# A change to a kernel

A Trainium2 kernel in raw Bass. Each change is traced through the code before it is run; then its result is given, and at the end why.

## The inputs

From the reference program:

~~~python
D_MODEL = 1024
BATCH = 1
SEQ = 512
DEPTH = 2
DEC_BATCH = 8
DEC_SEQ = 4
PAST_LEN = 4096
PAGE_SIZE = 128
D_MIX = D_MODEL
GROUP_WIDTH = D_MIX // 4
HEAD_DIM = 64
CONV_WIDTH = 4
EPS = 1e-6
SSD_WIDTH = GROUP_WIDTH
SSD_HEADS = SSD_WIDTH // HEAD_DIM
SSD_STATE = 64
SSD_GROUPS = 2
SSD_CONV_DIM = SSD_WIDTH + 2 * SSD_GROUPS * SSD_STATE
SSD_CHUNK = 64
RET_WIDTH = GROUP_WIDTH
RET_HEADS = RET_WIDTH // HEAD_DIM
RET_CHUNK = 64
ROPE_BASE = 10000.0
GLA_WIDTH = GROUP_WIDTH
GLA_HEADS = 4
GLA_KEY_WIDTH = GLA_WIDTH // 2
GLA_DK = GLA_KEY_WIDTH // GLA_HEADS
GLA_DV = GLA_WIDTH // GLA_HEADS
GLA_GATE_RANK = 16
GLA_GATE_TEMP = 16.0
GLA_CHUNK = 16
LRU_WIDTH = GROUP_WIDTH
LRU_BLOCKS = LRU_WIDTH // HEAD_DIM
LRU_BLOCK_DIM = HEAD_DIM
LRU_C = 8.0
D_FF = -(-8 * D_MODEL // (3 * 256)) * 256
IN_DIM = sum(IN_WIDTHS)
kernel_name = 'hybrid_parallel_heads_decode_step'
~~~

The reference program's inputs, by name, type and shape:

~~~text
x_prompt: float32 [1, 512, 1024]
x_sample: float32 [8, 4, 1024]
state_ssd_conv: float32 [2, 8, 3, 512]
state_ssd: float32 [2, 8, 4, 64, 64]
state_ret: float32 [2, 8, 4, 64, 64]
state_gla: float32 [2, 8, 4, 32, 64]
state_lru_conv: float32 [2, 8, 3, 256]
state_lru: float32 [2, 8, 256]
norm_mix: float32 [2, 1024]
w_in: float32 [2, 1024, 3092]
ssd_conv_w: float32 [2, 4, 512]
ssd_conv_b: float32 [2, 512]
ssd_dt_bias: float32 [2, 4]
ssd_a_log: float32 [2, 4]
ssd_d: float32 [2, 4]
ssd_norm: float32 [2, 256]
ret_norm: float32 [2, 256]
gla_w_gate2: float32 [2, 16, 128]
gla_b_gate: float32 [2, 128]
gla_norm: float32 [2, 256]
lru_conv_w: float32 [2, 4, 256]
lru_conv_b: float32 [2, 256]
lru_w_a: float32 [2, 4, 64, 64]
lru_b_a: float32 [2, 256]
lru_w_x: float32 [2, 4, 64, 64]
lru_b_x: float32 [2, 256]
lru_lambda: float32 [2, 256]
w_out: float32 [2, 1024, 1024]
norm_ffn: float32 [2, 1024]
w_gate: float32 [2, 1024, 2816]
w_up: float32 [2, 1024, 2816]
w_down: float32 [2, 2816, 1024]
norm_final: float32 [1024]
~~~

## The kernel

This version passes the check below. Parts that the changes do not touch are left out, as marked.

~~~python
from contextlib import ExitStack
import numpy as np
import concourse.bass as bass
from concourse import mybir
ALU = mybir.AluOpType
ACT = mybir.ActivationFunctionType
F32 = mybir.dt.float32
F32R = mybir.dt.float32r
P = 128
DM = 1024
KT = DM // P
DEPTH = 2
SEQ = 512
NSEQ = 8
SLEN = 4
NS = NSEQ * SLEN
TOK = SEQ + NS
HALF = TOK // 2
PITCH = 320
PAST = 4096
EPS = 1e-6
DFF = 2816
# ... lines 23 to 28 stand in the diff
CW = STREAM - 3
IN_UNITS = [("misc", None), ("xbc", 256), ("xbc", 384), ("xbc", 512), ("xbc", 640), ("lx", 2836), ("lx", 2964),
            ("gq", 1796), ("gk", 1924), ("gv", 2052), ("gv", 2180), ("rk", 1028), ("rk", 1156),
            ("rq", 772), ("rq", 900), ("rv", 1284), ("rv", 1412), ("z", 0), ("z", 128),
            ("ly", 2580), ("ly", 2708), ("gr", 2324), ("gr", 2452), ("rg", 1540), ("rg", 1668)]
# ... lines 34 to 37 left out
GROUP = KT
GROUPS = [(p, min(GROUP, FT - p)) for p in range(0, FT, GROUP)]
GROUP0 = [FFN0 + 2 * p + KT * g for g, (p, _) in enumerate(GROUPS)]
NUNIT = FFN0 + 2 * FT + KT * len(GROUPS)
NPLAIN = FFN0 + KT * len(GROUPS)
ALL = DEPTH * NUNIT
# ... lines 44 to 46 left out
def down_unit(g, m):
    return GROUP0[g] + 2 * GROUPS[g][1] + m
PLAIN = {u: u for u in range(FFN0)}
PLAIN |= {down_unit(g, m): FFN0 + KT * g + m for g in range(len(GROUPS)) for m in range(KT)}
DOWN_C = [2 * PLAIN[down_unit(g, 1)] + 1 for g in range(len(GROUPS))]
DOWN_A = [2 * PLAIN[down_unit(g, 2)] for g in range(len(GROUPS))]
BORROWED |= {q: 4 for q in DOWN_C}
BORROWED |= {q: (p + n) % 2 for q, (p, n) in zip(DOWN_A, GROUPS)}
RAWS = 4
RAW_PLACE = [layer * (NUNIT + 1) + u + (u >= FFN0) for layer in range(DEPTH) for u in range(NUNIT)]
RAW_SLOT = [place % RAWS for place in RAW_PLACE]
RAW_LOADS = [16 * RAW_SLOT[:n + 1].count(RAW_SLOT[n]) for n in range(ALL)]
def weight_order():
    order = [("unit", u) for u in range(FFN0)]
    for g, (first, n) in enumerate(GROUPS):
# ... lines 62 to 68 left out
        order += [("unit", down_unit(g, m)) for m in range(KT)]
# ... lines 70 to 73 left out
STEPS = [(layer, *name) for layer in range(DEPTH) for name in ORDER]
# ... lines 75 to 84 left out
    layer, kind, i = STEPS[j]
    if kind == "unit":
        if (layer, i) in ((0, 0), (0, 1)):
# ... lines 88 to 102 left out
    at, out = 0, {}
# ... lines 104 to 107 left out
CONST, NCONST = columns([
# ... lines 109 to 113 left out
    ("ret_decay", 512), ("centre", P), ("cos", TOK), ("sin", TOK), ("ret_q", 256)])
# ... lines 115 to 117 left out
PARAM, NPARAM = columns([
    ("norm_ffn", 8), ("norm_next", 8), ("ssd_conv_w", 16), ("ssd_conv_b", 4), ("lru_conv_w", 8),
# ... lines 120 to 165 left out
    def __init__(self, sem, per_layer, start=0):
        self.sem, self.per_layer, self.start = sem, per_layer, start
    def at(self, layer, n):
        return layer * self.per_layer + (self.start + n)
def trunk(nc, weights, params, consts, x, s_ssd, s_ret, s_gla, y, o_conv, o_ssd, o_ret, o_gla, o_lru,
          n_ssd, n_ret, n_gla):
    with ExitStack() as ctx:
        def sb(name, cols, dt=F32, parts=P):
            return ctx.enter_context(nc.sbuf_tensor(name, [parts, *cols], dt))
        def sem(name):
            return ctx.enter_context(nc.semaphore(name))
# ... lines 177 to 186 left out
        rs_bcast = sb("rs_bcast", [TOK])
# ... lines 188 to 221 left out
        sq = Vx[:, 1024:1024 + 2 * TOK].rearrange("p (t n) -> p t n", t=2)
# ... lines 223 to 253 left out
        misc = lru_0[0:64, 0, 0:TOK]
        lru_g, lru_a = (lru_0[:, 0, :], ct[:, 0, :]), (lru_0[:, 1, :], ct[:, 1, :])
        lru_m, lru_u = (lru_0[:, 2, :], cbuf[:, 0, :]), (lru_0[:, 3, :], cbuf[:, 1, :])
        for n, i in (("ssd", G_SSD), ("gla", G_GLA), ("lru", G_LRU)):
            gh[i], gl[i] = (sb(kind + n, [2, 2, PITCH], F32R)[:, :, :, 0:HALF] for kind in ("gh_", "gl_"))
        bank = [ctx.enter_context(nc.psum_tensor(f"bank{i}", [P, 512], F32)) for i in range(8)]
        dense, M = bank[0:3], bank[3:8]
        bank_a, bank_b, bank_c = M[0:2], M[2:4], M[4]
        first, second = slice(0, HALF), slice(HALF, TOK)
# ... lines 263 to 271 left out
        def par(layer, name, i=0, n=1):
            at, _ = PARAM[name]
            return pr[:, layer, at + i:at + i + n]
# ... lines 275 to 284 left out
        sum_made = signal("sum_made", 3 * FT)
# ... lines 286 to 292 left out
        h_new = signal("h_new", 2 * KT)
        h_squared = signal("h_squared", 2 * KT, KT)
# ... lines 295 to 301 left out
        rstd_done = signal("rstd_done", 2, 1)
        rs_spread = signal("rs_spread", 2, 1)
        p1_taken, u2_taken, u3_taken, a_taken, b_read, b_taken, c_taken = (
            signal(n, FT) for n in ("p1_taken", "u2_taken", "u3_taken", "a_taken", "b_read", "b_taken", "c_taken"))
        gate_out = signal("gate_out", FT)
        gate_silu = signal("gate_silu", FT)
        act_out = signal("act_out", FT)
        act_hi = signal("act_hi", FT)
        act_lo = signal("act_lo", FT)
# ... lines 311 to 321 left out
        TAIL = CW - SEQ
# ... lines 323 to 334 left out
        n_sq, n_mm, n_mean, n_root, n_rstd = (
            signal(n, 3) for n in ("n_sq", "n_mm", "n_mean", "n_root", "n_rstd"))
        n_spread = signal("n_spread", 6)
        n_used = signal("n_used", 6)
        cent_mm, cent_first, cent_second, cent_out = (
# ... lines 340 to 345 stand in the diff
            return row[:, 3 + SEQ:STREAM].rearrange("p (b l) -> p b l", b=NSEQ)[:, :, first:first + n]
        def dense_bank(layer, q):
            return (M[BORROWED[q]] if q in BORROWED else dense[(layer * (2 * NPLAIN) + q) % 3])[:, 0:HALF]
        def norm_banks(i):
            return (dense[2], dense[0], dense[1]) if i == 0 else (M[4], M[0], M[1])
# ... lines 351 to 354 left out
        def place(j):
            return slice(BLOCK0[j] % RING * BLOCK, (BLOCK0[j] % RING + WIDE[j]) * BLOCK)
# ... lines 357 to 367 left out
        def by_sequence(cols):
            return cols.rearrange("p (b l) -> p b l", b=NSEQ)
        block = ctx.enter_context(nc.Block())
        @block.sync
        def _(sp):
            def load(n):
                sp.dma_start(raw_cols(n), weights[n]).then_inc(raw_loaded[RAW_SLOT[n]], 16)
            load(0)
            for i in range(KT // 2):
                sp.dma_start(h[:, 2 * i:2 * i + 2, :], x[:, 2 * i:2 * i + 2, :]).then_inc(x_loaded[i], 16)
            sp.wait_ge(x_loaded[1], 16)
            load(1)
            sp.wait_ge(x_loaded[KT // 2 - 1], 16)
            load(2)
            sp.dma_start(S1[:, 0:NEXACT], consts[:, NCONST + KT:NCONST + KT + NEXACT]).then_inc(exact_loaded, 16)
            sp.wait_ge(lo_vector, 1)
            load(3)
            sp.dma_start(cs[:, 0:LATE], consts[:, 0:LATE]).then_inc(consts_loaded, 16)
            for n in range(4, ALL):
                before = max(i for i in range(n) if RAW_SLOT[i] == RAW_SLOT[n])
                layer, u = divmod(before, NUNIT)
                if u in PLAIN:
                    j = step(layer, "unit", u)
                    if LOW_BY[j] == FROM_HBM:
                        sp.wait_ge(hi_done, j + 1)
                    else:
                        sp.wait_ge(lo_pool if LOW_BY[j] == ON_POOL else lo_vector, LOWS[j])
                else:
                    p = next(p for p in range(FT) if u - gate_unit(p) in (0, 1))
                    sp.wait_ge(hi_done, step(layer, "P3" if u > gate_unit(p) else "P2", p) + 1)
                    sp.wait_ge(sum_made.sem, sum_made.at(layer, 3 * p + 3))
                load(n)
                if n == 9:
                    sp.dma_start(cs[:, LATE:], consts[:, LATE:CENTRE]).then_inc(late_consts_loaded, 16)
                if n % NUNIT == 9:
                    sp.dma_start(centre_tile[:], consts[:, CENTRE:ROTATION]).then_inc(late_consts_loaded, 16)
# ... lines 404 to 413 stand in the diff
            for j in range(2, len(STEPS)):
                layer, kind, i = STEPS[j]
                if (kind, i) == ("unit", 7):
                    pool.wait_ge(dense_done, layer * (2 * NPLAIN) + 2)
                    nc.gpsimd.dma_start(head_rows[:], consts[:, NCONST + KT + NEXACT:].rearrange("p (r c) -> p r c", r=2)).then_inc(head_rows_loaded, 16)
# ... lines 419 to 429 left out
        def _(act):
            a = nc.scalar.activation
            def hi_first(j):
                act.wait_ge(raw_loaded[j], 16)
                a(wh[:, place(j)], raw_cols(j), ACT.Copy).then_inc(hi_done, 1)
            def hi_block(j, negated_before=False):
# ... lines 436 to 443 left out
                if LOW_BY[j] == FROM_HBM and not negated_before:
                    a(wl[:, place(j)], whole, ACT.Copy, scale=-1.0).then_inc(negated, 1)
                a(wh[:, place(j)], whole, ACT.Copy).then_inc(hi_done, 1)
            def negate_after(j, ahead):
# ... lines 448 to 450 left out
                a(wl[:, place(ahead)], raw_cols(n, lo, width), ACT.Copy, scale=-1.0).then_inc(negated, 1)
            def hi_after(j, negated_before=False):
                layer, kind, i = STEPS[j]
                if kind == "unit":
                    act.wait_ge(dense_done, 2 * (layer * NPLAIN + PLAIN[i] + 1))
                else:
                    act.wait_ge(product_done, PRODUCTS[j])
# ... lines 458 to 466 stand in the diff
                    return
                a(xh[:, m], halves(h[:, m, :]), ACT.Copy, scale=gain(m)).then_inc(h_squared.sem, 1)
            def next_part(layer, m):
                k, gain = m // 2, par(layer, "norm_ffn", m)
                act.wait_ge(h_new.sem, h_new.at(layer, m + 1))
                if k:
                    act.wait_ge(x_summed.sem, x_summed.at(layer, 2 * k))
                if m % 2 == 0:
                    a(u2[:, 0, :], h[:, m, first], ACT.Copy, scale=gain)
                    a(xh[:, m, 0], h[:, m, first], ACT.Copy, scale=gain).then_inc(x_part.sem, 1)
                else:
                    a(u2[:, 1, :], h[:, m, second], ACT.Copy, scale=gain)
                    a(xh[:, m], halves(h[:, m, :]), ACT.Copy, scale=gain).then_inc(x_part.sem, 1)
                if m >= 3:
                    act.wait_ge(sq_added.sem, sq_added.at(layer, m - 2))
                a(sq[:, m % 2, :] if m else sq_sum[:], h[:, m, :], ACT.Square).then_inc(h_squared.sem, 1)
            def sums_hi(layer, k):
                act.wait_ge(x_summed.sem, x_summed.at(layer, 2 * k + 1))
                a(xh[:, 2 * k, 1], x_sum[:, 3, :], ACT.Copy).then_inc(x_sum_hi.sem, 1)
                act.wait_ge(x_summed.sem, x_summed.at(layer, 2 * k + 2))
                a(sxh[:, :, k, :], x_sum[:, 0:3, :], ACT.Copy).then_inc(x_sum_hi.sem, 1)
# ... lines 488 to 493 left out
            for m in range(KT):
                act.wait_ge(x_loaded[m // 2], 16)
                a(xh[:, m], halves(h[:, m, :]), ACT.Copy, scale=tz[:, 0, m:m + 1]).then_inc(x_rounded, 1)
            hi_first(1)
            for m in range(KT):
                if m >= 3:
                    act.wait_ge(sq_added.sem, m - 2)
                a(sq[:, m % 2, :] if m else sq_sum[:], h[:, m, :], ACT.Square).then_inc(h_squared.sem, 1)
            hi_first(2)
            for layer in range(DEPTH):
# ... lines 504 to 507 left out
            for layer in range(DEPTH):
                if layer == 0:
                    act.dma_start(pg[:], params[layer][:, GATES_AT:]).then_inc(gates_loaded.sem, 16)
                def dt(_=None):
                    act.wait_ge(params_loaded, 16 * DEPTH)
                    a(ssd_rate[:], par(layer, "a_log", 0, 5), ACT.Exp)
# ... lines 514 to 517 left out
                def silu_conv(t):
                    act.wait_ge(conv_done.sem, conv_done.at(layer, t + 1))
                    a(xbc[:, t, 0:SEQ], ct[:, t % 2, 0:SEQ], ACT.Silu)
                    a(by_sequence(xbc[:, t, SEQ:TOK]), samples(ct[:, t % 2, :], 0), ACT.Silu).then_inc(conv_silu.sem, 1)
# ... lines 522 to 525 left out
                def ssd_a_(c):
                    act.wait_ge(ssd_a.sem, ssd_a.at(layer, c + 1))
                    if c == SAMPLE:
# ... lines 529 to 534 left out
                    a(K[:, 0:P], M[1][:, 384:512], ACT.Copy).then_inc(ssd_k.sem, 1)
                def gla_copies(c):
                    act.wait_ge(gla_a.sem, gla_a.at(layer, c + 1))
                    a(V[:], M[1][:, 0:256], ACT.Copy)
                    a(K[:, 0:P], M[1][:, 256:384], ACT.Copy).then_inc(gla_kv.sem, 1)
                def gla_a_(c):
                    if c < SAMPLE:
# ... lines 542 to 544 left out
                def ret_a_(c):
                    if c < SAMPLE:
                        act.wait_ge(ret_a.sem, ret_a.at(layer, c + 1))
                        a(V[:], M[3][:, 256:512], ACT.Copy).then_inc(ret_v.sem, 1)
                def lru_gates(_=None):
                    for t in range(2):
                        act.wait_ge(lru_mm.sem, lru_mm.at(layer, t + 1))
                        for i, (out, bias) in enumerate(((lru_m, "lru_b_a"), (lru_g, "lru_b_x"))):
                            a(out[t][:, 0:SEQ], M[2 * t + i][:], ACT.Sigmoid, bias=par(layer, bias, t))
                            at = (2 * t + i) * TAIL
                            ins = a(out[t][:, SEQ:CW], M[4][:, at:at + TAIL], ACT.Sigmoid, bias=par(layer, bias, t))
# ... lines 556 to 599 left out
                def squares(src):
                    a(sq, src, ACT.Square).then_inc(n_sq.sem, 1)
                def high(i, g, t, src):
                    act.wait_ge(y_out.sem, y_out.at(layer, i + 1))
                    a(gh[g][:, t], halves(src), ACT.Copy).then_inc(y_hi.sem, 1)
# ... lines 605 to 614 left out
                def ret_squares(_=None):
                    act.wait_ge(cent_mm.sem, cent_mm.at(layer, 1))
                    a(sq[:, 1, 0:SEQ], M[1][:], ACT.Square).then_inc(cent_second.sem, 1)
# ... lines 618 to 620 left out
                    a(sq[:, :, SEQ:TOK], rv[:, :, SEQ:TOK], ACT.Square).then_inc(n_sq.sem, 1)
# ... lines 622 to 636 left out
                for s in range(2 * NIN):
# ... lines 638 to 651 left out
                    for name, *args in SLOTS.get(s, []):
                        if name in stages:
                            stages[name](*args)
                        if (name, *args) == ("ssd_b", SAMPLE):
# ... lines 656 to 663 left out
                        if (name, *args) == ("gla_b", SAMPLE):
# ... lines 665 to 668 left out
                        if (name, *args) == ("ret_b", SAMPLE):
# ... lines 670 to 673 left out
                if layer + 1 < DEPTH:
                    act.dma_start(pg[:], params[layer + 1][:, GATES_AT:]).then_inc(gates_loaded.sem, 16)
                def take_p1(p):
                    act.wait_ge(product_done, PRODUCTS[step(layer, "P1", p)])
                    act.wait_ge(c_taken.sem, c_taken.at(layer, p))
                    a(p1[:], bank_a[p % 2][:, 0:HALF], ACT.Copy).then_inc(p1_taken.sem, 1)
                def take_u2(p):
                    act.wait_ge(product_done, PRODUCTS[step(layer, "P6", p)])
                    if layer * FT + p >= 2:
                        act.wait_ge(b_taken.sem, b_taken.at(layer, p - 1))
                    a(u2[:, p % 2, :], bank_a[p % 2][:, 0:HALF], ACT.Copy).then_inc(u2_taken.sem, 1)
                def take_u3(p):
                    act.wait_ge(product_done, PRODUCTS[step(layer, "P7", p)])
                    act.wait_ge(b_read.sem, b_read.at(layer, p))
                    a(u3[:], bank_a[p % 2][:, 0:HALF], ACT.Copy).then_inc(u3_taken.sem, 1)
# ... lines 689 to 691 left out
                def act_high(p):
                    act.wait_ge(act_out.sem, act_out.at(layer, p + 1))
                    a(operand(p % GROUP)[0], halves(up[:]), ACT.Copy).then_inc(act_hi.sem, 1)
# ... lines 695 to 703 left out
                for g, (p0, n) in enumerate(GROUPS):
# ... lines 705 to 734 left out
                    hi_after(step(layer, "P3", p))
                    act_high(p)
                    for m in range(KT):
                        hi_after(step(layer, "unit", down_unit(g, m)))
# ... lines 739 to 744 stand in the diff
            v = nc.vector
            tt, ts, stt, copy = v.tensor_tensor, v.tensor_scalar, v.scalar_tensor_tensor, v.tensor_copy
            def rms_mean(layer, i):
                stat = norm_banks(i)[0]
                dve.wait_ge(stat_done.sem, stat_done.at(layer, i + 1))
                ts(rstd[:, 0:4], stat[:, 0:4], 1.0 / DM, EPS, ALU.mult, ALU.add)
                ts(rstd[0:NS, 4:5], stat[0:NS, 4:5], 1.0 / DM, EPS, ALU.mult, ALU.add).then_inc(mean_done.sem, 1)
            def rms_inverse(layer, i):
                dve.wait_ge(root_done.sem, root_done.at(layer, i + 1))
                v.reciprocal(rstd[:, 0:5], rstd[:, 0:5]).then_inc(rstd_done.sem, 1)
            def rms_copies(layer, i):
                _, prompt, sample = norm_banks(i)
                dve.wait_ge(rs_spread.sem, rs_spread.at(layer, i + 1))
                copy(rs_bcast[:, 0:SEQ], prompt[:])
                copy(rs_bcast[:, SEQ:TOK], sample[:, 0:NS])
                dve.drain()
            def rms_rstd(layer, i):
                rms_mean(layer, i)
                rms_inverse(layer, i)
                rms_copies(layer, i)
            def add_squares(m):
                if 0 < m < KT - 1:
                    dve.drain()
                    tt(sq_sum[:], sq_sum[:], sq[:, m % 2, :], ALU.add).then_inc(sq_added.sem, 1)
            def xl_tile(layer, i, m, gain):
                dve.wait_ge(h_squared.sem, h_squared.at(layer, i * KT + m + 1))
                if (layer, i) == (DEPTH - 1, 1):
                    return add_squares(m)
                stt(xl[:, m], halves(h[:, m, :]), gain, xh[:, m].bitcast(F32), ALU.mult,
                    ALU.subtract).then_inc(xl_done.sem, 1)
                add_squares(m)
# ... lines 776 to 783 left out
            for m in range(KT):
                dve.wait_ge(x_rounded, m + 1)
                stt(xl[:, m], halves(h[:, m, :]), tz[:, 0, m:m + 1], xh[:, m].bitcast(F32), ALU.mult,
# ... lines 787 to 789 left out
            for m in range(1, KT - 1):
                dve.wait_ge(h_squared.sem, m + 1)
                add_squares(m)
            dve.wait_ge(exact_loaded, 16)
            copy(cx[:], S1[:, 0:NEXACT]).then_inc(exact_done, 1)
            rms_rstd(0, -1)
            for layer in range(DEPTH):
                def take(u, half):
                    q = 2 * PLAIN[u] + half
                    dve.wait_ge(dense_done, layer * (2 * NPLAIN) + (q + 1))
                    return dense_bank(layer, q), slice(half * HALF, (half + 1) * HALF)
                def conv(t, half):
                    u, slot = 1 + t, t % 3
                    acc, cols = take(u, half)
                    row = cbuf[:, slot, :]
                    if half == 0:
                        if t == 0:
                            dve.wait_ge(params_loaded, 16 * DEPTH)
                        v.memset(row[:, 0:3], 0.0)
                        copy(samples(row, 0, 3), par(layer, "history", t * 24, 24).rearrange("p (b l) -> p b l", b=NSEQ))
                        tt(row[:, 3:3 + HALF], acc, rs_bcast[:, cols], ALU.mult).then_inc(dense_free.sem, 1)
                        return
                    n = SEQ - HALF
                    tt(row[:, 3 + HALF:3 + SEQ], acc[:, 0:n], rs_bcast[:, HALF:SEQ], ALU.mult)
                    tt(samples(row, 3), by_sequence(acc[:, n:HALF]), by_sequence(rs_bcast[:, SEQ:TOK]),
                       ALU.mult).then_inc(dense_free.sem, 1)
                    dve.drain()
                    copy(conv_out[:, t, 0:3], row[:, SEQ:SEQ + 3])
                    copy(conv_out[:, t, 3:27].rearrange("p (b l) -> p b l", b=NSEQ), samples(row, 4, 3))
                    if t < 4:
                        taps(t)
                def taps(t):
                    row = cbuf[:, t % 3, :]
                    w, b = ("ssd_conv_w", par(layer, "ssd_conv_b", t)) if t < 4 else ("lru_conv_w", par(layer, "lru_conv_b", t - 4))
# ... lines 824 to 826 left out
                    ts(out, row[:, 0:CW], par(layer, w, 4 * (t % 4)), b, ALU.mult, ALU.add)
                    for j in range(1, 4):
                        dve.drain()
                        ins = stt(out, row[:, j:j + CW], par(layer, w, 4 * (t % 4) + j), out, ALU.mult, ALU.add)
                    ins.then_inc(conv_done.sem, 1)
                def evacuate(u, half):
                    name = IN_UNITS[u][0]
                    if name in ("xbc", "lx"):
                        return conv(u - 1, half)
                    if half == 0 and name in ("z", "gr", "ly"):
                        dve.drain()
                    acc, cols = take(u, half)
# ... lines 839 to 851 left out
                    tt(dst, acc, rs_bcast[:, cols], ALU.mult).then_inc(dense_free.sem, 1)
# ... lines 853 to 916 left out
                def ssd_a_sample():
                    dve.wait_ge(ssd_a.sem, ssd_a.at(layer, SAMPLE + 1))
# ... lines 919 to 925 left out
                    dve.wait_ge(ssd_dx.sem, ssd_dx.at(layer, SAMPLE + 1))
# ... lines 927 to 967 left out
                def lru_scan(t):
# ... lines 969 to 972 left out
                    stt(lru_m[t][:, 0:CW], lru_m[t][:, 0:CW], 1.0, lru_u[t][:, 0:CW], ALU.add, ALU.mult).then_inc(lru_prod.sem, 1)
# ... lines 974 to 982 left out
                    copy(lru_last[:, t, 1:9].unsqueeze(2), samples(hl[:, t, :], 3, 1)).then_inc(lru_free.sem, 1)
# ... lines 984 to 1088 left out
                def ret_b_(c):
                    _, off, n = CH[c]
                    dve.wait_ge(ret_b.sem, ret_b.at(layer, c + 1))
                    if c == SAMPLE:
# ... lines 1093 to 1095 left out
                        for t in range(2):
                            cols = slice(512 * t, 512 * t + 512)
                            stt(S1[:, cols], S0[:, cols], cst("ret_last_s")[:, t:t + 1], M[t][:], ALU.mult, ALU.add)
                    else:
                        copy(rv[:, :, off:off + n], M[3][:, 0:256].rearrange("p (t i) -> p t i", t=2))
                        for t in range(2):
                            cols = slice(64 * t, 64 * t + 64)
                            if c == 0:
                                copy(S_ret[:, cols], M[0][:, cols])
                            else:
                                stt(S_ret[:, cols], S_ret[:, cols], cst("ret_last")[:, t:t + 1], M[0][:, cols],
# ... lines 1107 to 1120 left out
                def normed(buf, cols, gain, spread):
                    return stt(buf[:, cols], buf[:, cols], gain, spread, ALU.mult, ALU.mult)
# ... lines 1123 to 1125 left out
                prompt, sample = slice(0, SEQ), slice(SEQ, TOK)
                def gla_norm_(i):
                    dve.wait_ge(n_spread.sem, n_spread.at(layer, i + 1))
                    if i < 2:
                        ins = normed(gv[:, i, :], prompt, par(layer, "gla_norm", i), M[4][:])
                    else:
                        for t in range(2):
                            ins = normed(gv[:, t, :], sample, par(layer, "gla_norm", t), M[4][:, t * NS:(t + 1) * NS])
                    ins.then_inc(n_used.sem, 1)
                def ssd_norm_(i):
                    dve.wait_ge(n_spread.sem, n_spread.at(layer, 4 + i))
                    for t in range(2):
                        ins = normed(xbc[:, t, :], sample if i else prompt, par(layer, "ssd_norm", t),
# ... lines 1139 to 1148 left out
                def lru_out(t):
                    dve.wait_ge(gate_act.sem, gate_act.at(layer, 3 + t))
                    tt(tz[:, t, prompt], tz[:, t, prompt], hl[:, t, prompt], ALU.mult)
                    tt(by_sequence(tz[:, t, sample]), by_sequence(tz[:, t, sample]), samples(hl[:, t, :], 0),
                       ALU.mult).then_inc(y_out.sem, 1)
                    low(2 + t, G_LRU, t, tz[:, t, :])
                def centre(_=None):
                    dve.wait_ge(cent_mm.sem, cent_mm.at(layer, 1))
                    copy(rv[:, 0, prompt], M[0][:]).then_inc(cent_first.sem, 1)
                    copy(rv[:, :, sample], M[2][:, 0:2 * NS].rearrange("p (t n) -> p t n", t=2))
                    dve.drain().then_inc(cent_out.sem, 1)
                    dve.wait_ge(cent_second.sem, cent_second.at(layer, 1))
                    copy(rv[:, 1, prompt], M[1][:])
                def ret_norm_(_=None):
                    dve.wait_ge(n_spread.sem, n_spread.at(layer, 6))
                    for t in range(2):
                        normed(rv[:, t, :], prompt, par(layer, "ret_norm", t), M[t][:])
                        ins = normed(rv[:, t, :], sample, par(layer, "ret_norm", t), M[2][:, t * NS:(t + 1) * NS])
# ... lines 1167 to 1184 left out
                            stages[name](*args)
                    if s in (12, 13):
                        taps(s - 8)
                def add_to_h(u, m):
                    for half in range(2):
# ... lines 1190 to 1195 stand in the diff
                    dve.wait_ge(raw_loaded[RAW_SLOT[n + 1]], RAW_LOADS[n + 1])
                    dve.drain()
                    tt(wsum[:, 0:2 * BLOCK], raw_cols(n + 1), raw_cols(n, BLOCK), ALU.subtract).then_inc(sum_made.sem, 1)
                def second_sum(p):
# ... lines 1200 to 1210 left out
                def part_low(m):
                    dve.wait_ge(x_part.sem, x_part.at(layer, m + 1))
                    parts = slice(0, 1) if m % 2 == 0 else slice(0, 2)
                    stt(xl[:, m, parts], halves(h[:, m, :])[:, parts], par(layer, "norm_ffn", m), xh[:, m, parts].bitcast(F32), ALU.mult,
                        ALU.subtract).then_inc(x_ready.sem, 1)
                def x_sums(k):
                    even, odd = 2 * k, 2 * k + 1
                    dve.wait_ge(x_part.sem, x_part.at(layer, odd + 1))
                    stt(x_sum[:, 0, :], h[:, even, second], par(layer, "norm_ffn", even), u2[:, 1, :], ALU.mult, ALU.add)
                    dve.drain()
                    tt(x_sum[:, 3, :], x_sum[:, 0, :], u2[:, 0, :], ALU.subtract).then_inc(x_summed.sem, 1)
                    stt(x_sum[:, 1, :], h[:, even, second], neg_gain[:, even:even + 1], u2[:, 0, :], ALU.mult, ALU.add)
                    dve.drain()
                    stt(x_sum[:, 2, :], h[:, odd, first], par(layer, "norm_ffn", odd), x_sum[:, 3, :], ALU.mult,
# ... lines 1225 to 1230 left out
                ts(neg_gain[:], par(layer, "norm_ffn", 0, KT), -1.0, None, ALU.mult)
                for m in range(KT):
                    add_to_h(OUT0 + m, m)
                    dve.drain().then_inc(h_new.sem, 1)
                    if m > 1:
                        dve.wait_ge(h_squared.sem, h_squared.at(layer, m))
# ... lines 1237 to 1241 left out
                    else:
                        x_sums(m // 2)
                        if m == KT - 1:
                            rms_mean(layer, 0)
# ... lines 1246 to 1256 left out
                def gate_sum(p):
                    dve.wait_ge(product_done, PRODUCTS[step(layer, "P2", p)])
                    dve.wait_ge(p1_taken.sem, p1_taken.at(layer, p + 1))
                    tt(tz[:, p % 2, first], bank_c[:, 0:HALF], p1[:], ALU.add).then_inc(c_taken.sem, 1)
                    dve.drain()
                def gate_first(p):
                    tt(tz[:, p % 2, first], tz[:, p % 2, first], rs_bcast[:, first], ALU.mult)
                x_sums_low(KT // 2 - 1)
                rms_inverse(layer, 0)
# ... lines 1266 to 1268 left out
                rms_copies(layer, 0)
                def gate_second(p):
                    dve.wait_ge(product_done, PRODUCTS[step(layer, "P4", p)])
                    tt(tz[:, p % 2, second], bank_a[p % 2][:, 0:HALF], rs_bcast[:, second], ALU.mult).then_inc(a_taken.sem, 1)
                    dve.drain().then_inc(gate_out.sem, 1)
                def up_second(p):
                    dve.wait_ge(u3_taken.sem, u3_taken.at(layer, p + 1))
                    dve.drain()
                    tt(up[:, second], bank_b[p % 2][:, 0:HALF], u3[:], ALU.add).then_inc(b_read.sem, 1)
                def product(p):
                    dve.wait_ge(gate_silu.sem, gate_silu.at(layer, p + 1))
                    tt(tz[:, p % 2, :], tz[:, p % 2, :], rs_bcast[:], ALU.mult)
                    dve.wait_ge(product_done, PRODUCTS[step(layer, "P3", p)])
                    tt(up[:, first], bank_b[p % 2][:, 0:HALF], u2[:, p % 2, :], ALU.add).then_inc(b_taken.sem, 1)
# ... lines 1283 to 1288 left out
                for g, (p0, n) in enumerate(GROUPS):
# ... lines 1290 to 1312 left out
                            product_low(p - 1)
                        up_second(p)
                        if more:
                            sum_low("P7", p + 1)
                    gate_second(p)
# ... lines 1318 to 1328 stand in the diff
                        if m == 4:
                            second_sum(p + 1)
                            last_sum(p + 1)
                        if m == 5:
                            sum_low("P6", p + 1)
                            sum_low("P5", p + 1)
# ... lines 1335 to 1343 stand in the diff
            mm = nc.tensor.matmul
            def turn(out, src, n_in=P):
                return nc.tensor.transpose(out, src, exact("ident", n_in, 0, n_in).bitcast(F32))
            def spread(out, c):
                n = CH[c][2]
                return turn(out, rstd[0:n, c:c + 1].to_broadcast([n, P]), n)
            def square_sums(layer, i):
                pe.wait_ge(sq_added.sem, sq_added.at(layer, (i + 1) * (KT - 2)))
                stat = norm_banks(i)[0]
# ... lines 1353 to 1361 stand in the diff
            def spread_rstd(layer, i):
                pe.wait_ge(rstd_done.sem, rstd_done.at(layer, i + 1))
                _, prompt, sample = norm_banks(i)
                for c, off, n in CH:
                    ins = spread(sample[:, 0:n] if c == SAMPLE else prompt[:, off:off + n], c)
                ins.then_inc(rs_spread.sem, 1)
            for layer in range(DEPTH):
# ... lines 1369 to 1374 left out
                def unit_half(u, half, rhs, ks, before=None, steps=None):
                    q, j = 2 * PLAIN[u] + half, step(layer, "unit", u)
                    steps = range(len(ks)) if steps is None else steps
                    if steps[0] == 0:
                        if q not in BORROWED:
                            pe.wait_ge(dense_free.sem, dense_free.at(layer, q + 1 - 3))
                        if half == 0:
                            weights_ready(j)
                    bank_ = dense_bank(layer, q)
                    for i in steps:
                        if before is not None and half == 0:
# ... lines 1386 to 1388 left out
                        for pass_, (wt, xx) in enumerate(((wh, hi), (wh, lo), (wl, hi))):
                            ins = mm(bank_, wt[:, at:at + P], xx[:, half], start=(i == 0 and pass_ == 0),
# ... lines 1391 to 1393 left out
                def part(kind, k):
                    if kind == "P1":
                        return xh[:, 2 * k, 0], xl[:, 2 * k, 0]
                    if kind in ("P2", "P4"):
                        half = 0 if kind == "P2" else 1
                        return xh[:, 2 * k + 1, half], xl[:, 2 * k + 1, half]
# ... lines 1400 to 1403 left out
                def product(kind, p, steps=range(KT // 2), fresh=False):
# ... lines 1405 to 1408 left out
                    for k in steps:
# ... lines 1410 to 1413 left out
                        for pass_, (wt, xx) in enumerate(((wh, hi), (wh, lo), (wl, hi))):
                            ins = mm(b[:, 0:HALF], wt[:, at:at + P], xx,
# ... lines 1416 to 1419 left out
                def first_products(p):
                    if layer * FT + p >= 2:
                        pe.wait_ge(a_taken.sem, a_taken.at(layer, p - 1))
                    product("P1", p)
                    if layer * FT + p >= 1:
# ... lines 1425 to 1435 left out
                def product_5(p):
                    if layer * FT + p >= 2:
# ... lines 1438 to 1444 left out
                def dt(_=None):
                    pe.wait_ge(dt_out.sem, dt_out.at(layer, 1))
                    for c, off, n in CH[:SAMPLE]:
                        mm(M[4][0:n, 4 * c:4 * c + 4], misc[32:36, off:off + n], cx[32:36, 32:36].bitcast(F32),
                           start=True, stop=True)
                    for d, hd in enumerate((0, 2, 1, 3)):
                        ins = mm(M[4][32 * d:32 * d + 32, 16:17], misc[32:36, SEQ:TOK], cx[32:36, 32 + hd:33 + hd].bitcast(F32),
# ... lines 1452 to 1477 left out
                def ssd_a_sample():
                    off = SEQ
                    pe.wait_ge(ssd_s.sem, ssd_s.at(layer, SAMPLE))
# ... lines 1481 to 1494 left out
                def ssd_b_sample():
                    pe.wait_ge(ssd_bin.sem, ssd_bin.at(layer, SAMPLE + 1))
# ... lines 1497 to 1647 left out
                def ret_b_(c):
# ... lines 1649 to 1666 left out
                    for hd in range(4):
                        t, e = hd // 2, hd % 2
                        cols = slice(64 * hd, 64 * hd + 64)
# ... lines 1670 to 1723 left out
                def ret_norm_(_=None):
                    pe.wait_ge(n_rstd.sem, n_rstd.at(layer, 3))
                    for t in range(2):
                        for c in range(4):
                            head_spread(M[t][:, c * P:(c + 1) * P], c, t)
                        ins = head_spread(M[2][:, t * NS:(t + 1) * NS], SAMPLE, t)
# ... lines 1730 to 1736 left out
                for s in range(2 * NIN):
# ... lines 1738 to 1741 left out
                    elif s == 1 and layer == 0:
                        for k in range(KT):
                            for half in range(2):
                                unit_half(0, half, x_operand, range(KT), operand_ready, range(k, k + 1))
                    elif s == 1:
# ... lines 1747 to 1750 left out
                        spread_rstd(layer, -1)
                        for half in range(2):
                            unit_half(0, half, x_operand, range(KT), operand_ready, range(KT - 1, KT))
# ... lines 1754 to 1756 left out
                    if (s, layer) == (3, 0):
                        pe.wait_ge(exact_done, 1)
                        spread_rstd(layer, -1)
# ... lines 1760 to 1764 left out
                for steps in (range(KT - 2), range(KT - 2, KT)):
                    for half in range(2):
                        unit_half(OUT0, half, operand, OUT_K, result_ready, steps)
                for m in range(1, KT):
                    for half in range(2):
                        unit_half(OUT0 + m, half, operand, OUT_K)
# ... lines 1771 to 1787 left out
                spread_rstd(layer, 0)
                product_7(0)
                for g, (p0, n) in enumerate(GROUPS):
# ... lines 1791 to 1803 left out
                    def down(m, half, steps=None):
                        unit_half(down_unit(g, m), half, operand, range(n), ready if m == 0 else None, steps)
# ... lines 1806 to 1814 left out
                    for k in (n - 2, n - 1):
                        for m, half in ((0, 0), (0, 1), (1, 0), (1, 1), (2, 0)):
                            down(m, half, range(k, k + 1))
                    down(2, 1)
                    for m in range(3, KT):
                        for half in range(2):
                            down(m, half)
            square_sums(DEPTH, -1)
            last_squares(DEPTH, -1)
            spread_rstd(DEPTH, -1)
def cut(a):
    a = np.asarray(a)
    return np.moveaxis(a.reshape(a.shape[0] // P, P, *a.shape[1:]), 0, 1)
def constants():
    out = np.zeros((P, NCONST + NEXACT + NPICK), np.float32)
    def put(name, a):
        a = np.asarray(a, np.float64)
        at, w = CONST[name] if name in CONST else EXACT[name]
# ... lines 1833 to 1874 left out
    pos = np.concatenate([np.arange(SEQ), PAST + np.arange(NS) % SLEN]).astype(np.float32)
# ... lines 1876 to 1879 left out
def pack_weights(w_in, w_out, w_gate, w_up, w_down):
    units = np.zeros((DEPTH * NUNIT, P, KT, P), np.float32)
    lr0, dt0 = 2308, 768
    for d in range(DEPTH):
        out = units[d * NUNIT:(d + 1) * NUNIT]
        for u, (_, c) in enumerate(IN_UNITS):
# ... lines 1886 to 1893 left out
        for first in range(0, FT, GROUP):
            n = min(GROUP, FT - first)
# ... lines 1896 to 1902 left out
    return units.reshape(DEPTH * NUNIT, P, KT * P)
def pack_params(i):
    out = np.zeros((DEPTH, P, NPARAM), np.float32)
    for d in range(DEPTH):
# ... lines 1907 to 1912 left out
        put("norm_next", cut(i["norm_mix"][d + 1] if d + 1 < DEPTH else i["norm_final"]))
# ... lines 1914 to 1974 left out
~~~

## The check

Each version is built for the chip and then run in the instruction-level simulator with its race detector on. The run must end, and the outputs must be finite and agree with the reference within bounds. A version can fail by a data race, a semaphore race, a deadlock, NaN or inf, wrong values, a read of memory that it has not written, or a refusal by the build. The simulator fills memory that was never written with NaN and refuses most reads of bytes that still belong to an earlier tile.

## Change 1, to the kernel above

~~~diff
--- before.py
+++ after.py
@@ -23,6 +23,7 @@
 FT = DFF // P
 CH = [(c, c * P, P) for c in range(SEQ // P)] + [(4, SEQ, NS)]
 SAMPLE = 4
+Y_PARTS = [(0, 2), (2, 4), (4, 6), (6, 7), (7, 8)]
 GDK = 32
 CLAMP = 40.0 * 16.0
 STREAM = 3 + SEQ + NSEQ * (3 + SLEN)
@@ -340,6 +341,7 @@
             signal(n, 1) for n in ("cent_mm", "cent_first", "cent_second", "cent_out"))
         x_rounded, exact_done = sem("x_rounded"), sem("exact_done")
         y_final, y_stored = sem("y_final"), sem("y_stored")
+        last_half, half_squared, rs_copied = sem("last_half"), sem("half_squared"), sem("rs_copied")
         def operand(k):
             return gh[k // 2][:, k % 2], gl[k // 2][:, k % 2]
         def samples(row, first, n=SLEN):
@@ -404,10 +406,10 @@
                     sp.dma_start(rotation[:], consts[:, ROTATION:NCONST]).then_inc(late_consts_loaded, 16)
             for s in range(RAWS):
                 sp.wait_ge(raw_loaded[s], 16 * RAW_SLOT.count(s))
-            for i in range(KT // 2):
-                sp.wait_ge(y_final, 2 * i + 2)
-                sp.dma_start(y[:, 2 * i:2 * i + 2, :], h[:, 2 * i:2 * i + 2, :]).then_inc(y_stored, 16)
-            sp.wait_ge(y_stored, 16 * (KT // 2))
+            for start, end in Y_PARTS:
+                sp.wait_ge(y_final, end)
+                sp.dma_start(y[:, start:end, :], h[:, start:end, :]).then_inc(y_stored, 16)
+            sp.wait_ge(y_stored, 16 * len(Y_PARTS))
             sp.wait_ge(stored, DEPTH * STORES)
         @block.gpsimd
         def _(pool):
@@ -458,9 +460,15 @@
                 for ahead in NEXT[j]:
                     hi_block(ahead, negated_before)
             def next_operand(layer, i, m, gain):
-                act.wait_ge(h_new.sem, h_new.at(layer, i * KT + m + 1))
                 if m >= 3:
                     act.wait_ge(sq_added.sem, sq_added.at(layer, i * (KT - 2) + m - 2))
+                if (layer, i, m) == (DEPTH - 1, 1, KT - 1):
+                    act.wait_ge(last_half, 1)
+                    a(sq[:, m % 2, 0:HALF], h[:, m, 0:HALF], ACT.Square).then_inc(half_squared, 1)
+                    act.wait_ge(h_new.sem, h_new.at(layer, i * KT + m + 1))
+                    a(sq[:, m % 2, HALF:TOK], h[:, m, HALF:TOK], ACT.Square).then_inc(h_squared.sem, 1)
+                    return
+                act.wait_ge(h_new.sem, h_new.at(layer, i * KT + m + 1))
                 square = a(sq[:, m % 2, :] if m else sq_sum[:], h[:, m, :], ACT.Square)
                 if (layer, i) == (DEPTH - 1, 1):
                     square.then_inc(h_squared.sem, 1)
@@ -739,6 +747,11 @@
                         if p == FT - 1:
                             next_operand(layer, 1, m, lambda m: par(layer, "norm_next", m))
                 root(layer, 1)
+                if layer == DEPTH - 1:
+                    _, prompt, sample = norm_banks(1)
+                    act.wait_ge(rs_spread.sem, rs_spread.at(layer, 2))
+                    a(rs_bcast[:, 0:SEQ], prompt[:], ACT.Copy).then_inc(rs_copied, 1)
+                    a(rs_bcast[:, SEQ:TOK], sample[:, 0:NS], ACT.Copy).then_inc(rs_copied, 1)
                 act.wait_ge(stored, (layer + 1) * STORES)
         @block.vector
         def _(dve):
@@ -1190,6 +1203,8 @@
                         acc, cols = take(u, half)
                         ins = tt(h[:, m, cols], h[:, m, cols], acc, ALU.add)
                         ins.then_inc(dense_free.sem, 1)
+                        if half == 0 and u == down_unit(len(GROUPS) - 1, KT - 1) and layer == DEPTH - 1:
+                            dve.drain().then_inc(last_half, 1)
                 def weight_sums(p):
                     n = layer * NUNIT + gate_unit(p)
                     dve.wait_ge(raw_loaded[RAW_SLOT[n]], RAW_LOADS[n])
@@ -1318,11 +1333,11 @@
                     product(p)
                     product_low(p)
                     for m in range(KT):
+                        if p == FT - 1 and m:
+                            xl_tile(layer, 1, m - 1, par(layer, "norm_next", m - 1))
                         add_to_h(down_unit(g, m), m)
                         if p == FT - 1:
                             dve.drain().then_inc(h_new.sem, 1)
-                            if m:
-                                xl_tile(layer, 1, m - 1, par(layer, "norm_next", m - 1))
                             continue
                         if m == 3:
                             weight_sums(p + 1)
@@ -1335,9 +1350,17 @@
                         if m == 6:
                             sum_low("P7", p + 1)
                 xl_tile(layer, 1, KT - 1, par(layer, "norm_next", KT - 1))
-                rms_rstd(layer, 1)
-                dve.drain()
-            for m in range(KT):
+                rms_mean(layer, 1)
+                rms_inverse(layer, 1)
+                if layer < DEPTH - 1:
+                    rms_copies(layer, 1)
+            _, prompt, sample = norm_banks(1)
+            dve.wait_ge(rs_spread.sem, rs_spread.at(DEPTH, 0))
+            gain = par(DEPTH - 1, "norm_next", 0)
+            stt(h[:, 0, 0:SEQ], h[:, 0, 0:SEQ], gain, prompt[:], ALU.mult, ALU.mult)
+            stt(h[:, 0, SEQ:TOK], h[:, 0, SEQ:TOK], gain, sample[:, 0:NS], ALU.mult, ALU.mult).then_inc(y_final, 1)
+            dve.wait_ge(rs_copied, 2)
+            for m in range(1, KT):
                 stt(h[:, m, :], h[:, m, :], par(layer, "norm_next", m), rs_bcast[:], ALU.mult, ALU.mult).then_inc(y_final, 1)
         @block.tensor
         def _(pe):
@@ -1353,9 +1376,14 @@
                 for c, off, n in CH:
                     mm(stat[0:n, c:c + 1], sq_sum[:, off:off + n], ones[:], start=(c == 0), stop=False, skip_group_check=True)
             def last_squares(layer, i):
-                pe.wait_ge(h_squared.sem, h_squared.at(layer, (i + 1) * KT))
+                if (layer, i) == (DEPTH, -1):
+                    pe.wait_ge(half_squared, 1)
+                else:
+                    pe.wait_ge(h_squared.sem, h_squared.at(layer, (i + 1) * KT))
                 stat = norm_banks(i)[0]
                 for c, off, n in CH:
+                    if (layer, i, c) == (DEPTH, -1, 2):
+                        pe.wait_ge(h_squared.sem, h_squared.at(layer, (i + 1) * KT))
                     ins = mm(stat[0:n, c:c + 1], sq[:, (KT - 1) % 2, off:off + n], ones[:], start=False, stop=True,
                              skip_group_check=True)
                 ins.then_inc(stat_done.sem, 1)
~~~

### Trace

1. Hunks in order.
 - `Y_PARTS`: five (start, end) spans.
 - New semaphores `last_half`, `half_squared`, `rs_copied`.
 - SP: five stores of `h` to `y`, waits on `y_final`, `y_stored`.
 - ACT `next_operand`: the `sq_added` wait moves ahead of `h_new`; the last tile's square is cut at HALF = 272.
 - ACT tail: in the last layer, copies of `prompt` and `sample` (PSUM) into `rs_bcast`.
 - DVE `add_to_h`: a drain with `last_half` after half 0.
 - DVE last-p loop: `xl_tile(m-1)` moves ahead of `add_to_h(m)`.
 - DVE tail: `rms_copies` only below the last layer; tile 0 is scaled from PSUM, tiles 1..7 from `rs_bcast`.
 - PE `last_squares`: waits on `half_squared`, then on `h_squared` at c = 2.

2. Stores. Ends are 2, 4, 6, 7, 8. `y_final` gets 1 from the second `stt` of tile 0 and 1 from each of tiles 1..7: 8 in all. The spans cover 0..7 once each. `sp.wait_ge(y_stored, 16 * len(Y_PARTS))` is 80 = 5 × 16 and is the only wait on it, so no partial count is used. Tile 0's first `stt` has no increment, but it precedes the incrementing one on VectorE, a strict FIFO engine per the Trainium skill's TensorE page. Closed.

3. Does moving `xl_tile(m-1)` forward deadlock?
 - Trip m = 1: DVE waits for `h_squared` of tile 0. ACT needs `h_new` for tile 0, given at the end of DVE trip 0, and no `sq_added`.
 - Trip m = 4: `xl_tile(3)` needs ACT's tile 3, which needs `sq_added` 1 (from trip 2) and `h_new` 4 (from trip 3). Both exist.
 - Trip m = 7: `xl_tile(6)` needs tile 6: `sq_added` 4 and `h_new` 7. Both exist.
 - ACT runs `hi_after` for down unit m-1 first, which waits on `dense_done` for that unit. Its unborrowed half 1, at number q, asks for `dense_free` q+1-3, so only earlier units need be freed, and trips up to m-2 have done that. No wait points at `add_to_h(m)`.
 The cycle question closes on these lines.

4. Is DVE data order kept by the move? `xl_tile(m-1)` reads `h[:, m-1]`, written in the preceding trip and followed by `dve.drain().then_inc(h_new.sem, 1)`. `add_squares` has its own drain before reading `sq_sum`. In layer 0 `xl` is now written before the next `add_to_h`; any aliasing of `xl` sits in left-out lines. In the last layer `xl_tile` returns before writing `xl`.

5. The split square. Slot m%2 = 1 last held tile 5. The wait `sq_added` + 5 covers `add_squares(5)`, its only printed reader. Half 0 of `h[:, 7]` is signalled by the drain on `last_half`, reached once: the last group's unit 7 in the last layer. ACT then reads columns 0..271 while DVE writes 272..543: disjoint. The second square waits for `h_new` and gives the eighth `h_squared`. ACT and DVE cannot wait in a ring here, because DVE passes `last_half` before waiting for `h_squared`.

6. PE. c = 0 and 1 read columns 0..255, inside the first 272. c = 2 reads 256..383 and waits first on `h_squared.at(2, 0)` = 2·16 + 8 = 40, the full count. `square_sums(DEPTH, -1)` waits for all adds; it can now start before `add_to_h(7)`. Its bank is `norm_banks(-1)[0]` = M[4], last borrowed by `DOWN_C` (unit 1), read in trip 1. Unit 7's halves use dense banks, so nothing meets there.

7. Final spread. `rs_spread` is incremented five times: layers 0 and 1 with i = -1 and 0, then DEPTH with -1. ACT waits for `at(1, 2)` = 2+1+2 = 5; DVE waits for `at(2, 0)` = 4+1 = 5. The counts agree, and ACT's wait follows `root(layer, 1)`, so DVE's reciprocal can proceed. `rs_copied` reaches 2 after both ACT copies, and `rs_bcast` is read only after that. Older `rs_bcast` readers on DVE precede the drains and the rstd chain that PE waited for. `stt(h[:, 0, ...], ..., prompt[:])` has one PSUM input and one SBUF input plus a pointer scalar, which is legal for VectorE. F32 outputs go to SBUF. Closed for counts and legality.

8. Which banks do the two engines touch after that common wait? `norm_banks(1)` gives (M[4], M[0], M[1]), so `prompt` is M[0] and `sample` is M[1].
 - ACT: `a(rs_bcast[:, 0:SEQ], prompt[:], ACT.Copy)`, 512 columns of M[0] on 128 partitions, then 32 columns of M[1].
 - DVE: `stt(h[:, 0, 0:SEQ], h[:, 0, 0:SEQ], gain, prompt[:], ...)`, the same 512 columns of M[0], then `sample` in M[1].
 Both are released by the same fifth increment of `rs_spread`. `rs_copied` is waited on only after both DVE reads, and ACT waits for nothing from DVE after them. So is the pair ordered? No: the two 512-column reads of one bank, all four quadrants, can run side by side.

9. Is read against read a fault? The Trainium skill's PSUM page says that two different engines on one bank and quadrant at once raise `PSUM_COLLISION`, ScalarE read with VectorE read included, and that colliding readers mostly get wrong data. The printed kernel treats it that way: in `centre` DVE takes M[0] while ACT's `ret_squares` takes M[1], and DVE then waits for `cent_second` before `copy(rv[:, 1, prompt], M[1][:])`. ACT's only act before `cent_second` is a read of M[1], so that wait separates two reads of one bank. The old tail had DVE alone read M[0] and M[1].

10. Could timing keep them apart? ACT is waiting at `rs_spread` after `root`; DVE is waiting there after `rms_inverse`. Both have only that wait left, so overlap is the expected case, several hundred nanoseconds on M[0]. M[1] may be met too, since each engine moves to `sample` next.

11. Weighing. Stores, counts, the cut square and the DVE reorder close. The one open place is the unordered ScalarE and VectorE read of M[0] (and M[1]) in the final normalisation, met on practically every schedule. It counts as a PSUM bank conflict if the detector takes reads against reads, which is the remaining doubt. The forecast is a failure by data race of the bank-conflict kind.

Verdict before the run: it fails with a data race (chance of passing: 27 in 100).

### Result

The version failed with a data race.

~~~text
PsumBankConflict: PSUM bank conflict (core 0): Activation READ(bank3) and the earlier DVE READ(bank3) both use PSUM bank 3, partitions 0-31, and nothing orders them: the earlier instruction is DVE instruction #1688 and engine Activation is only synchronized with DVE instructions through #1687.
Prior Instruction I-7181 : DVE TensorScalarPtr wait:S[rs_spread]>=5 out=[dt.float32@h_set:[[4352, 128], [1, 512]]] in=[dt.float32@h_set:[[4352, 128], [1, 512]], dt.float32@pr_set+239:[[462, 128], [1, 1]], dt.float32@bank3_set:[[512, 128], [1, 512]]] op0=AluOpType.mult reverse0=False op1=AluOpType.mult reverse1=False apply_transpose=False is_tensor_scalar_addr=False is_scalar_tensor_tensor=True is_tensor_tensor_scan=False negate_second_output=False 
Current Instruction I-3715 : ACT Activation wait:S[rs_spread]>=5 out=[dt.float32@rs_bcast_set:[[544, 128], [1, 512]]] in=[dt.float32@bank3_set:[[512, 128], [1, 512]], 0, 1, 0] func=ActivationFunctionType.Copy  update:S[rs_copied]++1
~~~

## Trying a fix

Steps 8 and 9 found it: bank3 is M[0], I-7181 is tile 0's first `stt`, I-3715 is ACT's prompt copy, both released at `rs_spread` 5. M[1] has the same slip. Opposite bank orders with a handshake keep both direct reads.

~~~diff
--- before.py
+++ after.py
@@ -751,6 +751,7 @@
                     _, prompt, sample = norm_banks(1)
                     act.wait_ge(rs_spread.sem, rs_spread.at(layer, 2))
+                    a(rs_bcast[:, SEQ:TOK], sample[:, 0:NS], ACT.Copy).then_inc(rs_copied, 1)
+                    act.wait_ge(last_half, 2)
                     a(rs_bcast[:, 0:SEQ], prompt[:], ACT.Copy).then_inc(rs_copied, 1)
-                    a(rs_bcast[:, SEQ:TOK], sample[:, 0:NS], ACT.Copy).then_inc(rs_copied, 1)
                 act.wait_ge(stored, (layer + 1) * STORES)
         @block.vector
@@ -1358,5 +1359,6 @@
             dve.wait_ge(rs_spread.sem, rs_spread.at(DEPTH, 0))
             gain = par(DEPTH - 1, "norm_next", 0)
-            stt(h[:, 0, 0:SEQ], h[:, 0, 0:SEQ], gain, prompt[:], ALU.mult, ALU.mult)
+            stt(h[:, 0, 0:SEQ], h[:, 0, 0:SEQ], gain, prompt[:], ALU.mult, ALU.mult).then_inc(last_half, 1)
+            dve.wait_ge(rs_copied, 1)
             stt(h[:, 0, SEQ:TOK], h[:, 0, SEQ:TOK], gain, sample[:, 0:NS], ALU.mult, ALU.mult).then_inc(y_final, 1)
             dve.wait_ge(rs_copied, 2)
~~~

ACT reads M[0] only after the `stt` raises `last_half` to 2; DVE reads M[1] only after ACT's sample copy raises `rs_copied` to 1. Neither first read waits for the other engine, so no ring forms. The second increments of both semaphores follow the first on the same engine, so the earlier waits stay safe. The main remaining risk is a later fault that this stop hid, and little code follows. Chance of passing: 90 in 100.

The patched version passed the check.

The run confirms the order for both banks together; the `M[1]` hunk was not tested alone, and the patched version was not run on a chip. The patch cures the fault and adds no order beyond one engine per bank. It gives up the overlap of the two reads of `M[0]`: ACT's prompt copy now follows DVE's first `stt`. Tile 0 is still scaled straight from PSUM.

## Why change 1 failed

The deciding rule is on the Trainium skill's PSUM page: two different engines that access one bank and quadrant at the same time collide, reads against reads included. A common wait releases both engines but puts neither before the other.

Before change 1, `rms_copies` made DVE the only reader of these final banks.

A chip would be harmed where the reads overlap: the page measured `PSUM_COLLISION` and mostly wrong data for colliding readers. This kernel was not run on a chip.

The trace in hindsight. Steps 8 and 9 decided it: step 8 found both engines released by the same fifth `rs_spread`, and step 9 applied the read-against-read rule. The recounts hold: `rs_spread` 5, `h_squared` 2·16 + 8 = 40, `y_stored` 5 × 16 = 80, `y_final` 8.

The result settles step 11's "remaining doubt": the detector does take two reads as a conflict. Step 10's overlap and step 11's "practically every schedule" are estimates of timing; the message shows only missing order. Step 2 infers completion order from a strict FIFO queue; in the patched version tile 0's share of `y_final` is still raised only by its second `stt`, and the race detector accepted it. Step 4 leaves `xl` aliasing to left-out lines, and step 3 uses `dense_free` counts whose declaration is left out. The patched version passed with both untouched, so the check found no fault in either.

To carry over. When a PSUM evacuation is shared out to a second engine, check that every pair of ScalarE and VectorE accesses to the same bank and quadrant is ordered, even if both only read. A common wait does not order them; keep the two engines on different banks or quadrants, or make one wait for the other.
